# A change to a kernel

A Trainium2 kernel in raw Bass. Each change is traced through the code before it is run; then its result is given, and at the end why.

## The inputs

From the reference program:

~~~python
D_MODEL = 1024
BATCH = 1
SEQ = 512
DEPTH = 2
N_MIXERS = 2
N_A = (DEPTH + 1) // 2
N_B = DEPTH // 2
EPS = 1e-6
M_HEADS = 8
M_DV = D_MODEL // M_HEADS
M_DK = M_DV // 2
M_CHUNK = 128
GATE_CAP = 15.0
A_IN = 2 * M_HEADS * M_DK + 2 * D_MODEL + 2 * M_HEADS
G_CHUNK = 128
G_FFN = 4 * D_MODEL
G_HALF = G_FFN // 2
G_GROUP = 128
G_GROUPS = G_HALF // G_GROUP
FFN_HIDDEN = 4 * D_MODEL
DEPTH_2 = 1
Q_BLOCK = 128
H_A = 8
QK_NOPE = 128
QK_ROPE = 64
V_DIM = 128
Q_LORA = 256
KV_LORA = 128
ROPE_THETA = 10000.0
H_B = 16
KV_B = 4
GROUP = H_B // KV_B
HD_B = 64
WINDOW = 128
NUM_BUCKETS = 32
MAX_DISTANCE = 128
D_FF = 2816
CONV_W = 3
W_IN_SIZES = (Q_LORA, KV_LORA + QK_ROPE, H_B * HD_B, KV_B * HD_B, KV_B * HD_B, D_MODEL, D_MODEL)
W_IN_COLS = sum(W_IN_SIZES)
W_IN_SPLITS = tuple(int(s) for s in np.cumsum(W_IN_SIZES)[:-1])
_drawn_inputs = setup_inputs
def setup_inputs(seed=0):
    out = dict(first_inputs(seed))
    for name, value in second_inputs(seed + 1).items():
        if name != "x":
            out[name + "_2"] = value
    return out
def setup_inputs(seed=0):
    import zlib
    import numpy as np
    out = dict(_drawn_inputs(seed))
    spreads = {}
    factors = {'b_b_in': 7.853,
     'b_ln_g': 3.307,
     'b_ln_b': 8.0,
     'norm1_g_2': 5.248,
     'q_a_norm_g_2': 8.0,
     'kv_a_norm_g_2': 8.0,
     'sinks_2': 8.0,
     'conv_b_2': 19.99,
     'norm2_g_2': 7.882}
    for name, (base, spread) in spreads.items():
        noise = np.random.default_rng([zlib.crc32(name.encode()), seed]).standard_normal(out[name].shape)
        drawn = base * np.exp(spread * noise) if base else spread * noise
        out[name] = __import__('jax').numpy.asarray(drawn.astype(out[name].dtype))
    for name, factor in factors.items():
        out[name] = (out[name] * factor).astype(out[name].dtype)
    return out
~~~

## The kernel

This version passes the check below. Parts that the changes do not touch are left out, as marked.

~~~python
import math
from contextlib import ExitStack
import numpy as np
import concourse.bass as bass
from concourse import mybir
F32 = mybir.dt.float32
F32R = mybir.dt.float32r
I32 = mybir.dt.int32
ALU = mybir.AluOpType
ACT = mybir.ActivationFunctionType
AX = mybir.AxisListType.X
P = 128
S = 512
D = 1024
KB = D // P
NC = S // P
EPS = 1e-6
HID = 4 * D
HEADS = 8
# ... lines 20 to 23 left out
QL, KVL, ROPE = 256, 128, 64
WH, WKV, WD, SPAN = 16, 4, 64, 384
W_IN2 = QL + KVL + ROPE + WH * WD + 2 * WKV * WD + 2 * D
DFF = 2816
FB = DFF // P
# ... lines 29 to 34 left out
COL, at = {}, 0
# ... lines 36 to 40 left out
PHASES = [("a_in", 12, 2), ("a_out", 4, 2), ("ffn0", 32, 2), ("b_in", 16, 2), ("b_out", 8, 2), ("ffn1", 32, 2),
          ("in2", 8, 2), ("low", 4, 7), ("gates", 8, 2), ("out2", 4, 2), ("conv", 34, 2)]
LOW = [6, 6, 8, 8]
CONV = [(0, 8), (8, 8), (16, 6)]
T0, N0, t, n = {}, {}, 0, 0
for name, tiles, blocks in PHASES:
    T0[name], N0[name] = t, n
    t, n = t + tiles, n + tiles * blocks
TOTAL_Q = n // 4
NORMS = [("x0", 8), ("q_lat", 2), ("kv_lat", 1), ("fin", 1)]
NI = {name: i for i, (name, _) in enumerate(NORMS)}
SQ0 = {name: sum(k for _, k in NORMS[:i]) for i, (name, _) in enumerate(NORMS)}
BOUNDS = {"a_out": 0, "ffn0": 1, "b_out": 2, "ffn1": 3, "out2": 4}
G0 = {"ffn0": 0, "ffn1": HID // P}
GHI0 = {"ffn0": 4, "ffn1": HID // P + 8}
PAIRS = {name: 4 * i for i, name in enumerate(["a_out last", "ffn0 first", "ffn0 last", "b_out last", "ffn1 first",
                                               "ffn1 last", "in2 first", "out2 last"])}
NEXT = {"a_out": "ffn0", "ffn0": "b_in", "b_out": "ffn1", "ffn1": "in2", "out2": "conv"}
# ... lines 59 to 66 stand in the diff
PI_PARTS = [6.28125, math.floor((TWO_PI - 6.28125) * 2 ** 20) / 2 ** 20]
PI_PARTS.append(TWO_PI - sum(PI_PARTS))
PI_IN = float(np.nextafter(np.float32(math.pi), np.float32(0)))
def program(nc, A, out):
    ctx = ExitStack()
    with ctx:
        base = (nc.sbuf_base + 31) // 32 * 32
        place = {}
        def region(name, nbytes):
            place[name] = region.at
            region.at += nbytes
        region.at = base
        for name, kb in (("X", 16), ("H", 32), ("G", 32), ("U", 32), ("Y", 16), ("RAW", 16), ("WHI", 16),
                         ("WLO", 16), ("AD", 8), ("T", 8), ("S2", 4), ("C", 4)):
            region(name, kb * 1024)
        region("M", nc.sbuf_usable_end - region.at)
        def at(name, reg, shape, dt=F32, off=0):
            return nc.alloc_sbuf_tensor_at(name, shape, dt, offset=place[reg] + off)
# ... lines 85 to 92 left out
        def sem(name):
            if name not in sems:
                sems[name] = ctx.enter_context(nc.semaphore(name))
            return sems[name]
        X = at("x_res", "X", [P, KB, S])
# ... lines 98 to 105 left out
        ada_raw = at("ada_raw", "AD", [P, KB, 256])
# ... lines 107 to 119 left out
        V = sm("vcols", [P, NCOL])
# ... lines 121 to 129 left out
        bank = [ctx.enter_context(nc.psum_tensor(f"bank{i}", [P, S], F32)) for i in range(8)]
# ... lines 131 to 134 left out
        t5_dram = nc.dram_tensor("t5_rows", (WH, P, 512), F32).ap()
# ... lines 136 to 168 left out
        gw_raw, gw_hi, gw_lo = (at(n, "Y", [P, KB, P], dt, i * 4096)
                                for i, (n, dt) in enumerate((("gw_raw", F32), ("gw_hi", F32R), ("gw_lo", F32R))))
        C_bd = at("C_bd", "C", [P, 4, 256])
        kw = at("kw", "S2", [P, 4 * P])
        s8, lf8, b8, m8 = (at(n, "T", [8, S], F32, i * 2048) for i, n in enumerate(("s8", "lf8", "b8", "m8")))
        nm8, em8 = (at(n, "S2", [8, S], F32, i * 2048) for i, n in enumerate(("nm8", "em8")))
# ... lines 175 to 178 left out
        lnb_bc = at("lnb_bc", "AD", [P, 2 * D])
# ... lines 180 to 184 left out
        qb = at("qb", "G", [P, KB, S])
        kb = at("kb", "G", [P, 2, S], F32, 16384)
        vb = at("vb", "G", [P, NC, 256], F32, 20480)
# ... lines 188 to 195 left out
        kbs = at("kb_swapped", "G", [P, 2, S], F32, 24576)
# ... lines 197 to 199 left out
        gate_t = at("gate_t", "U", [P, 8, S], F32, 16384)
        vl = at("v_lat", "Y", [P, NC, D])
        qr = at("qr", "AD", [P, 4, S])
        cos = at("cos", "C", [P, S])
        sin = at("sin", "C", [P, S], F32, 2048)
        rt = [at(f"rope_tmp{i}", "S2", [P, S], F32, i * 2048) for i in range(2)]
        pos_i = at("pos_i", "Y", [P, S], I32)
        pos_f = at("pos_f", "Y", [P, S], F32, 2048)
        ang_i = at("ang_i", "Y", [P, S], I32, 4096)
# ... lines 209 to 215 stand in the diff
        soft = sm("soft", [P, 4, 8])
        x_out = at("x_out", "Y", [P, NC, D])
        def by_part(ap):
            x = ap[:, 0:1536].rearrange("p (k h d) -> p k h d", k=2, h=4)
            return x[:, :, :, 0:P], x[:, :, :, P:P + ROPE]
        def parts(ap):
            x = ap[:, 0:1536].rearrange("p (k n) -> p k n", k=2)
            return (x[:, :, 0:4 * P].rearrange("p k (h d) -> p k h d", h=4),
                    x[:, :, 4 * P:768].rearrange("p k (h d) -> p k h d", h=4))
        def r3(slot, kc=KB):
            return raw[slot][:, 0:kc * 256].rearrange("p (k n) -> p k n", k=kc)
        def cols(w, c0, n):
            return w.rearrange("(k p) n -> p k n", p=P)[:, :, bass.ds(c0, n)]
# ... lines 229 to 234 left out
        def _(sp):
            sp.dma_start(cst[:], A["cst"]).then_inc(sem("cst_in"), 16)
            for i, rows in enumerate(ROWS):
                r = 0
                for name, n in rows:
                    names = "abcd"[:len(A[name].shape)]
                    src = A[name].rearrange(" ".join(names) + " -> (" + " ".join(names) + ")")
                    src = src.rearrange("(r p) -> r p", p=P)
                    r0 = P if (name, n) == ("conv_w_2", 4) else 0
                    sp.dma_start(rows_sb[i][r:r + n, :], src[r0:r0 + n, :]).then_inc(sem("rows_in"), 16)
                    r += n
            xt = A["x"].rearrange("a (c p) d -> p (a c) d", p=P)
            for c in range(NC):
                sp.dma_start(x_tok[:, c, :], xt[:, c, :]).then_inc(sem("x_in"), 16)
            for a in range(ADA_HEAD):
                sp.dma_start(ada_head[a][:], cols(A["ada_w"][0], a * 256, 256)).then_inc(sem(f"ada_head{a // 2}"), 16)
            def tile_in(slot, dst, src, t):
                if t is not None:
                    sp.wait_ge(sem("split_done"), t - 1)
                sp.dma_start(dst, src).then_inc(sem(f"tile_in{slot}"), 16)
            w = A["a_w_in"][0]
            for s in range(2):
                tile_in(s, r3(s), cols(w, s * 256, 256), None)
# ... lines 258 to 262 left out
            for i in range(2):
                sp.dma_start(gw_raw[:, :, 32 * i:32 * i + 8], cols(w, A_IN - 16 + 8 * i, 8)).then_inc(sem("gates_in"), 16)
# ... lines 265 to 283 left out
            sp.dma_start(relb[:], A["rel_bias_2"]).then_inc(sem("t5_in"), 16)
            sp.dma_start(onehot[:], A["onehot"]).then_inc(sem("t5_in"), 16)
            sp.dma_start(bandm[:], A["bandm"]).then_inc(sem("t5_in"), 16)
            ffn(0, T0["ffn0"])
            n_tiles(A["b_w_in"][0], T0["b_in"], 2, 2 * D)
            sp.wait_ge(sem("h_ready1"), 8 * BOUNDS["ffn0"] + 1)
            sp.dma_start(bin_bc[:], row_bc(A["b_b_in"][:, 2 * D:4 * D])).then_inc(sem("bin_in"), 16)
            n_tiles(A["b_w_in"][0], T0["b_in"] + 2, 6, 2 * D + 512)
# ... lines 292 to 294 left out
            sp.dma_start(lng_bc[:], row_bc(A["b_ln_g"])).then_inc(sem("sgu_in"), 16)
            sp.dma_start(lnb_bc[:], row_bc(A["b_ln_b"])).then_inc(sem("sgu_in"), 16)
            sp.dma_start(ws_raw[:], A["b_ws"][0].rearrange("g t s -> t g s")).then_inc(sem("sgu_in"), 16)
            n_tiles(A["b_w_in"][0], T0["b_in"] + 8, 8)
            sp.wait_ge(sem("ln_scaled"), NC)
            sp.dma_start(bs_bc[:].rearrange("p g t -> p (g t)"), row_bc(A["b_bs"])).then_inc(sem("bs_in"), 16)
            w2 = A["b_w_out"][0].rearrange("(g r) n -> r g n", r=D)
            for g in range(2):
                for j in range(4):
                    tile_in(j % 2, r3(j % 2), cols(w2[:, g, :], j * 256, 256), T0["b_out"] + 4 * g + j)
            ffn(1, T0["ffn1"])
            w, t0 = A["w_in_2"][0], T0["in2"]
            tile_in(0, r3(0), cols(w, 0, 256), t0)
            tile_in(1, r3(1)[:, :, 0:192], cols(w, QL, 192), t0 + 1)
            for half in range(2):
                sp.wait_ge(sem(f"h_ready{half}"), 8 * BOUNDS["ffn1"] + 8)
            sp.dma_start(pos_i[:], row_bc(A["positions_2"])).then_inc(sem("second_in"), 16)
            sp.dma_start(sink[:], row_bc(A["sinks_2"])).then_inc(sem("second_in"), 16)
            n_tiles(w, t0 + 2, 6, QL + KVL + ROPE)
            t0 = T0["low"]
            for i in range(2):
                src = cols(A["w_q_b_2"][0], i * 768, 768)
                tile_in(i, raw[i][:, 0:1536].rearrange("p (k n) -> p k n", k=2), src, t0 + i)
            for i in range(2):
                tile_in(i, raw[i][:, 0:1024], A["w_kv_b_2"][0][:, i * 1024:i * 1024 + 1024], t0 + 2 + i)
            def gate_tile(g):
                half, j = GATE_TILES[g]
                tile_in(g % 2, r3(g % 2), cols(w, GATE0 + half * D + j * 256, 256), T0["gates"] + g)
            for g in range(2):
                gate_tile(g)
            sp.wait_ge(sem("evac3"), N0["in2"] // 4 + 2)
            sp.dma_start(krope[64:128], krope[0:64]).then_inc(sem("krope_in"), 16)
            sp.wait_ge(sem("block_done"), N0["low"] + sum(LOW))
            for i in range(2):
                sp.dma_start(kbs[64 * i:64 * i + 64], kb[64 - 64 * i:128 - 64 * i]).then_inc(sem("kbs_in"), 16)
# ... lines 330 to 346 stand in the diff
            for b0, nb in CONV:
                def ups(i, b0=b0, t0=t0):
                    for s in range(2):
                        tile_in(s, r3(s), cols(A["w_up_2"][0], 256 * i + b0 * P + s * DFF, 256), t0 + 2 * i + s)
                loop(sp, nb // 2, ups)
                t0 += nb
                for j in range(4):
                    src = down[:, b0:b0 + nb, j * 256:j * 256 + 256]
                    tile_in(j % 2, r3(j % 2, nb), src, t0 + j)
# ... lines 356 to 362 left out
        def _(pe):
            def evacuated(bk, q):
                pe.wait_ge(sem(f"evac{bk}"), q + 1)
            def tile(t, s, q, hi, lo, kc=KB, tok=False, ready=None):
# ... lines 367 to 369 left out
                for b in range(2):
                    evacuated(2 * s + b, q)
                    for half in range(2 if tok else 1):
                        for k in range(kc):
# ... lines 374 to 381 left out
                            else:
                                bs = slice(b * P, b * P + P)
                                ab = [(wh[:, k, bs], hi[:, k]), (wh[:, k, bs], lo[:, k]), (wl[:, k, bs], hi[:, k])]
                                o = bank[2 * s + b][:]
                            for j, (x, y) in enumerate(ab):
                                mm = pe.matmul(o, x, y, start=(k == 0 and j == 0), stop=(k == kc - 1 and j == 2))
                    mm.then_inc(sem("block_done"), 1)
# ... lines 389 to 436 left out
            def pair(t, q, hi, lo, ready=None, between=None, within=None):
                for half in range(2):
                    hs = slice(half * HALF, half * HALF + HALF)
                    for m in range(4):
# ... lines 441 to 455 left out
                        mm.then_inc(sem("block_done" if half else "half_done"), 1)
# ... lines 457 to 629 left out
            pe.matmul(bank[6][0:WH, :], relb[:], onehot[:], start=True, stop=True).then_inc(sem("t5_mm"), 1)
# ... lines 631 to 656 left out
            for half in range(2):
                for s in range(2):
# ... lines 659 to 676 left out
                    mm.then_inc(sem("block_done"), 1)
# ... lines 678 to 723 left out
            def low(s, t, jobs, ready):
# ... lines 725 to 727 left out
                for triples, kc in jobs:
# ... lines 729 to 733 left out
                    mm.then_inc(sem("block_done"), 1)
# ... lines 735 to 757 left out
            def la_scores(u):
# ... lines 759 to 761 left out
                r = slice(64 * (h % 2), 64 * (h % 2) + 64)
                cs = slice(c * P, c * P + P)
                pe.matmul(bank[4 + u % 4][:], qn[:, h, cs], kn[:, h, :], start=True, stop=False)
                pe.matmul(bank[4 + u % 4][:], qr[r, h // 2, cs], krope[r, 0, :], start=False, stop=True)\
                    .then_inc(sem("att_s"), 1)
            def turn(base, u, probs, blocks):
                pe.wait_ge(sem("att_p"), base + u + 1)
                if u >= 2:
                    pe.wait_ge(sem("att_pt"), base + u - 1)
                for k in range(blocks):
                    mm = pe.transpose(bank[2 + u % 2][:, k * P:k * P + P], probs[:, k * P:k * P + P], ident)
                mm.then_inc(sem("att_turned"), 1)
            def la_pv(u):
                h, c = u // NC, u % NC
                pe.wait_ge(sem("att_pt"), u + 1)
                if c == 0 and h >= 2:
                    pe.wait_ge(sem("la_o"), h - 1)
                for k in range(NC):
                    mm = pe.matmul(bank[h % 2][:, c * P:c * P + P], vl[:, k, h * P:h * P + P],
                                   pt[u % 4][:, k * P:k * P + P], start=(k == 0), stop=(k == NC - 1))
                mm.then_inc(sem("att_pv"), 1)
            units = HEADS * NC
            for u in range(units + LA_LAG + 2):
                if u < units:
                    la_scores(u)
                if LA_LAG + 2 <= u:
# ... lines 788 to 817 stand in the diff
                s = g % 2
                if k == 0:
                    if b == 0:
                        pe.wait_ge(sem("split_done"), T0["gates"] + g + 1)
                    if i:
                        last = N0["gates"] + i - 1
                        pe.wait_ge(sem(f"evac{last % 4}"), last // 4 + 2)
                wh, wl = (w[s][:].rearrange("p (k n) -> p k n", k=KB)[:, k, b * P:b * P + P] for w in (w_hi, w_lo))
                for j, (x, y) in enumerate([(wh, h_hi[:, k]), (wh, h_lo[:, k]), (wl, h_hi[:, k])]):
                    mm = pe.matmul(bank[7][:], x, y, start=(k == 0 and j == 0), stop=(k == KB - 1 and j == 2))
# ... lines 828 to 847 stand in the diff
            boundary("out2", t0 + 2, q0 + 1, h_hi, h_lo)
            def result_turn(b):
                o = bank[4 + b % 4 if b < 7 else 4]
                pe.wait_ge(sem("res_ready"), b + 1)
                if b >= 4:
                    pe.wait_ge(sem("out_copied"), b - 3 if b < 7 else 5)
                for c in range(NC):
                    mm = pe.transpose(o[:, c * P:c * P + P], X[:, b, c * P:c * P + P], ident)
                mm.then_inc(sem("res_turned"), 1)
            t0, q0 = T0["conv"], N0["conv"] // 4
            for b0, nb in CONV:
                def ups(i, t0=t0, q0=q0, b0=b0):
                    for s in range(2):
                        tile(t0 + 2 * i + s, s, q0 + i, h_hi, h_lo, ready=h_halves("out2") if s == 0 and b0 == 0 else None)
                loop(pe, nb // 2, ups)
                t0, q0 = t0 + nb, q0 + nb // 2
                for j in range(4):
                    if b0 + nb == FB and j == 3:
                        for b in range(4):
                            result_turn(b)
                    tile(t0 + j, j % 2, q0 + j // 2, g_hi, g_lo, kc=nb, ready=[(sem("conv_g"), b0 + 2)] if j == 0 else None)
# ... lines 869 to 875 left out
        def _(act):
            def done(s, b, q):
                act.wait_ge(sem("block_done"), 4 * q + 2 * s + b + 1)
            def w_split(u, s, n):
                act.wait_ge(sem(f"tile_in{s}"), 16 * (u + 2))
                act.wait_ge(sem("block_done"), n)
                act.activation(w_hi[s][:], raw[s][:], ACT.Copy).then_inc(sem("hi_done"), 1)
            def step_end(u, s, q):
                w_split(u, s, 4 * q + 2 * s + 2)
            def ada_in(a, layer, piece):
                act.wait_ge(sem("ada_summed"), a)
                act.dma_start(ada_raw[:], cols(A["ada_w"][layer], piece * 256, 256)).then_inc(sem("ada_in"), 16)
            def h_split(shift):
                for b in range(KB):
                    act.wait_ge(sem("hs_ready"), b + 1)
                    act.activation(h_hi[:, b], T[b % 4][:], ACT.Identity, bias=mods[:, shift + b:shift + b + 1])\
# ... lines 892 to 962 left out
            for s in range(2):
                act.wait_ge(sem(f"tile_in{s}"), 16)
# ... lines 965 to 967 left out
            def a_in(i, kind, i0):
                for s in range(2):
                    q = i + i0
                    for b in range(2):
# ... lines 972 to 984 left out
                        x.then_inc(sem(f"evac{2 * s + b}"), 1)
# ... lines 986 to 988 left out
            def gate_step(t):
# ... lines 990 to 1001 left out
                if t == 5:
# ... lines 1003 to 1005 left out
                    act.activation(b8[:], b8[:], ACT.Ln, bias=1.0).then_inc(sem("gate_funcs"), 1)
                if t == 8:
# ... lines 1008 to 1010 left out
                    act.activation(s_old8[:], s_old8[:], ACT.Exp).then_inc(sem("gate_funcs"), 1)
                if t == 11:
                    act.wait_ge(sem("gate_args"), 3)
                    act.activation(w_k[:], w_k[:], ACT.Exp).then_inc(sem("gate_funcs"), 1)
# ... lines 1015 to 1020 left out
            for c in range(-1, NC):
# ... lines 1022 to 1024 left out
                for hg in range(2 if c + 1 < NC else 0):
                    act.wait_ge(sem("m_a"), 2 * c + hg + 3)
                    act.activation(T[hg][:], T[hg][:], ACT.Exp).then_inc(sem("m_e"), 1)
# ... lines 1028 to 1040 left out
            act.dma_start(t5_dram, bandm[:].unsqueeze(1).broadcast_to([WH, P, 512])).then_inc(sem("t5_out"), 16)
            def ffn(name, ada, shift):
                u0, q0 = T0[name] // 2, N0[name] // 4
                def hidden(m, j, ready, hs=slice(0, S), out_of=None, evac=True):
# ... lines 1045 to 1047 left out
                    if evac:
                        r.then_inc(sem(f"evac{m}"), 1)
# ... lines 1050 to 1053 left out
                def group(g, ada=ada, last=False, first=False):
                    if first:
                        for half in range(2):
                            for m in range(4):
                                ready = ((sem("block_done"), 4 * q0 + m + 1) if half
# ... lines 1059 to 1062 left out
                    for j in range(2 if first else 0, 6 if last else 8):
# ... lines 1064 to 1066 left out
                        if j < 4:
                            for b in range(2):
                                act.wait_ge(sem("ffn_g"), G0[name] + 8 * g + 2 * j + b + 1)
                                hidden(2 * s + b, j, (sem("block_done"), 4 * q + 2 * s + b + 1))
# ... lines 1071 to 1080 left out
            def v_gelu(i, s, b):
                m = 2 * s + b
                act.wait_ge(sem(f"evac{m}"), q0 + i + 2)
# ... lines 1084 to 1095 left out
            def b_in_u(i):
                for s in range(2):
                    for b in range(2):
                        m = 2 * s + b
                        done(s, b, q0 + 4 + i)
                        act.activation(u_T[:, bass.ds(4 * i + m, 1), :].rearrange("p a n -> p (a n)"), bank[m][:],
                                       ACT.Gelu, bias=V[:, bass.ds(COL["b_b_in"] + 4 * i + m, 1)])\
                           .then_inc(sem(f"evac{m}"), 1)
# ... lines 1104 to 1118 left out
            for i in range(4):
                for s in range(2 if i else 0):
                    for b in range(2):
                        done(s, b, q0 + i)
                        m = 2 * s + b
                        src, scale = bank[m][:], 1.0
                        if i < 3:
                            dst, scale = qb[:, 4 * (i - 1) + m], WD ** -0.5
# ... lines 1127 to 1130 left out
                        act.activation(dst, src, ACT.Copy, scale=scale).then_inc(sem(f"evac{m}"), 1)
# ... lines 1132 to 1134 left out
                    act.wait_ge(sem(f"tile_in{s}"), 16 * (u0 + i + 2))
# ... lines 1136 to 1144 left out
                if i == 0:
                    for half in range(2):
                        hs = slice(half * HALF, half * HALF + HALF)
                        for m in range(4):
# ... lines 1149 to 1152 left out
                            rows = slice(0, 64 if m == 3 else P)
                            dst = [qlat[:, 0], qlat[:, 1], ckv[:, 0], krope[0:64, 0]][m]
                            x = act.activation(dst[:, hs], bank[4 * half + m][rows, hs], ACT.Copy)
                            if half:
                                x.then_inc(sem(f"evac{m}"), 1)
# ... lines 1158 to 1160 left out
                    for j, x in enumerate([qlat[:, 0], qlat[:, 1], ckv[:, 0]]):
# ... lines 1162 to 1165 left out
            n, u0 = N0["low"], T0["low"] // 2
            for t, blocks in enumerate(LOW):
                for j in range(blocks):
                    act.wait_ge(sem("block_done"), n + 1)
# ... lines 1170 to 1175 left out
                    act.activation(dst, bank[n % 4][:], ACT.Copy).then_inc(sem(f"evac{n % 4}"), 1)
                    n += 1
                w_split(u0 + t // 2, t % 2, n)
            scale = (P + ROPE) ** -0.5
            def turned_out(base, v, n):
                act.wait_ge(sem("att_turned"), base + v + 1)
                if v >= 4:
                    act.wait_ge(sem("att_pv"), base + v - 3)
                act.activation(pt[v % 4][:, 0:n], bank[2 + v % 2][:, 0:n], ACT.Copy).then_inc(sem("att_pt"), 1)
            units = HEADS * NC
            for u in range(units + LA_LAG):
                if u < units:
                    act.wait_ge(sem("la_max"), u + 1)
                    if u >= 4:
                        act.wait_ge(sem("att_turned"), u - 3)
                    act.activation(T[u % 4][:], bank[4 + u % 4][:], ACT.Exp, bias=soft[:, 0, u % 8:u % 8 + 1], scale=scale,
# ... lines 1192 to 1221 stand in the diff
            u0, q0 = T0["out2"] // 2, N0["out2"] // 4
            for i in range(2):
                y_squares(i, [X[:, 2 * i + b] for b in range(2)])
                step_end(u0, i, q0)
            boundary("out2", u0 + 1, q0 + 1, [X[:, b] for b in range(4, KB)], None)
            def result_copy(b):
                act.wait_ge(sem("res_turned"), b + 1)
                act.activation(x_out[:, :, b * P:b * P + P],
                               bank[4 + b % 4 if b < 7 else 4][:].rearrange("p (c n) -> p c n", c=NC), ACT.Copy)\
                   .then_inc(sem("out_copied"), 1)
            u0, q0 = T0["conv"] // 2, N0["conv"] // 4
            for gi, (b0, nb) in enumerate(CONV):
                def ups(i, u0=u0, q0=q0, b0=b0):
                    for s in range(2):
                        for b in range(2):
                            m = 2 * s + b
                            done(s, b, q0 + i)
                            act.wait_ge(sem("conv_g"), 2 * i + b0 + b + 1)
                            j = s * FB + b0 + 2 * i + b
                            act.activation(T[m][:], bank[m][:], ACT.Identity,
                                           bias=V[:, bass.ds(COL["conv_b_2"] + j, 1)],
                                           scale=V[:, bass.ds(COL["conv_w_2"] + 2 * FB + j, 1)]).then_inc(sem("conv_mid"), 1)
                        if s == 0:
                            for b in range(2):
                                act.wait_ge(sem(f"evac{b}"), q0 + i + 2)
                                act.activation(T[b][:], T[b][:], ACT.Silu).then_inc(sem("conv_silu"), 1)
                        else:
                            for b in range(2):
                                act.wait_ge(sem("conv_prod"), b0 + 2 * i + b + 1)
                                act.activation(g_hi[:, bass.ds(2 * i + b, 1), :].rearrange("p a n -> p (a n)"),
# ... lines 1252 to 1268 left out
            for c in (1, 3):
                act.activation(x_out[:, c], x_out[:, c], ACT.Copy, scale=rstd[:, c:c + 1]).then_inc(sem("out_normed1"), 1)
        @block.vector
        def _(dve):
            def done(s, b, q):
                dve.wait_ge(sem("block_done"), 4 * q + 2 * s + b + 1)
            def w_rest(u, s):
                dve.wait_ge(sem("hi_done"), 2 * u + s + 3)
                dve.tensor_tensor(w_lo[s][:], raw[s][:], f32(w_hi[s][:]), ALU.subtract).then_inc(sem("split_done"), 1)
# ... lines 1278 to 1297 left out
            def diagonal(name, dg=diag):
                dve.wait_ge(sem("pow_done"), NI[name] + 1)
                dve.tensor_tensor(dg[:].rearrange("p (c t) -> p c t", c=NC), ident.unsqueeze(1).broadcast_to([P, NC, P]),
                                  rstd[:].unsqueeze(2).broadcast_to([P, NC, P]), ALU.mult).then_inc(sem("diag_ready"), 1)
            def make_h(gain, shift):
                dve.wait_ge(sem("rs_ready"), 1)
                def rest(b):
                    dve.wait_ge(sem("hi_ready"), b + 1)
                    dve.scalar_tensor_tensor(h_lo[:, b], T[b % 4][:], mods[:, shift + b:shift + b + 1], f32(h_hi[:, b]),
                                             ALU.add, ALU.subtract).then_inc(sem("h_ready"), 1)
# ... lines 1308 to 1313 left out
            def boundary(name, q, y, add, y_gain_, gain, shift):
# ... lines 1315 to 1317 left out
                def y_out(half, m):
# ... lines 1319 to 1327 left out
                    if half == 0:
                        i.then_inc(sem(f"evac{m}"), 1)
# ... lines 1330 to 1424 left out
            def y_block(s, b, q, y, add, squared=False, first=False, last=False):
                done(s, b, q)
                m = 2 * s + b
                if add:
                    dve.tensor_tensor(y, y, bank[m][:], ALU.add).then_inc(sem(f"evac{m}"), 1)
                else:
                    dve.tensor_copy(y, bank[m][:]).then_inc(sem(f"evac{m}"), 1)
# ... lines 1432 to 1442 left out
            for b in range(4):
                dve.sem_inc(sem(f"evac{b}"), 1)
# ... lines 1445 to 1470 left out
            def a_in(i, i0=0, gate=False):
                for s in range(2):
# ... lines 1473 to 1476 left out
                    if gate:
                        for b in range(2):
                            m = 2 * s + b
                            dve.wait_ge(sem(f"evac{m}"), i + i0 + 2)
# ... lines 1481 to 1484 left out
            def gate_step(t):
                if t == 1:
                    dve.wait_ge(sem("gw_hi"), 1)
                    dve.tensor_scalar(b_gates[:], b_gates[:], 1.0 / CAP, None, ALU.mult)
                    dve.tensor_tensor(gw_lo[:], gw_raw[:], f32(gw_hi[:]), ALU.subtract).then_inc(sem("gw_split"), 1)
# ... lines 1490 to 1544 left out
            def decay(c):
# ... lines 1546 to 1549 left out
                if c < NC - 1:
                    dve.tensor_tensor(kw[:].rearrange("p (h d) -> p h d", h=8), k_tok[:, c].rearrange("p (h d) -> p h d", h=8),
                                      w_k[:, c].unsqueeze(2).broadcast_to([P, 8, DK]), ALU.mult).then_inc(sem("m_kw"), 1)
# ... lines 1553 to 1576 left out
            for c in range(NC):
# ... lines 1578 to 1626 left out
                for hg in range(2):
                    dve.wait_ge(sem("m_hi"), 2 * c + hg + 1)
                    dve.tensor_tensor(h_lo[:, hg:8:2, cs], v4(T[2 + hg]), f32(h_hi[:, hg:8:2, cs]),
                                      ALU.subtract).then_inc(sem("mix_out"), 1)
# ... lines 1631 to 1640 left out
            dve.tensor_tensor(bandm[:], bank[6][0:WH, :], bandm[:], ALU.add).then_inc(sem("t5_row"), 1)
# ... lines 1642 to 1697 left out
            def v_biased(i, m):
                bias = bin_bc[:, bass.ds((2 * i + m // 2) * 256, 256)].unsqueeze(1).broadcast_to([P, 2, 256])
                dve.tensor_tensor(T[m][:].rearrange("p (c n) -> p c n", c=2),
                                  bank[m][:].rearrange("p (c n) -> p c n", c=2), bias, ALU.add)\
                   .then_inc(sem(f"evac{m}"), 1)
            dve.drain()
            for b in range(2):
                for s in range(2):
                    dve.wait_ge(sem("block_done"), 4 * q0 + 2 * b + s + 1)
# ... lines 1707 to 1741 left out
            for j in range(4):
                dve.wait_ge(sem("ws_turned"), j + 1)
                dve.tensor_tensor(w_sT[:, 4 * j:4 * j + 4, :], v4(bank[4 + j]),
                                  keep01.unsqueeze(1).broadcast_to([P, 4, P]), ALU.mult).then_inc(sem("ws_masked"), 1)
            w_rest(u0 + 7, 0)
            dve.wait_ge(sem("bs_in"), 16)
            def sgu_rest(g):
                dve.wait_ge(sem("sgu_hi"), g + 1)
                dve.tensor_tensor((h_lo if g < 8 else g_lo)[:, g % 8], u_T[:, g], f32((h_hi if g < 8 else g_hi)[:, g % 8]),
                                  ALU.subtract).then_inc(sem("sgu_split"), 1)
# ... lines 1752 to 1806 left out
            for j in range(3):
# ... lines 1808 to 1810 left out
                dve.tensor_tensor(o, x, f32(hi), ALU.subtract).then_inc(sem("lat_split"), 1)
            for s in range(2):
                dve.wait_ge(sem("hi_done"), T0["low"] + s + 1)
                for x, y, hi in zip(parts(w_lo[s]), by_part(raw[s]), parts(w_hi[s])):
                    dve.tensor_tensor(x, y, f32(hi), ALU.subtract)
# ... lines 1816 to 1826 left out
            scale = (P + ROPE) ** -0.5
            units = HEADS * NC
            for u in range(units + LA_LAG + 4):
                i = u % 8
                if u < units:
                    dve.wait_ge(sem("att_s"), u + 1)
                    dve.tensor_reduce(soft[:, 0, i:i + 1], bank[4 + u % 4][:], AX, ALU.max)
                    dve.drain()
                    dve.tensor_scalar(soft[:, 0, i:i + 1], soft[:, 0, i:i + 1], -scale, None, ALU.mult)\
                       .then_inc(sem("la_max"), 1)
                if 1 <= u <= units:
                    v, i = u - 1, (u - 1) % 8
                    dve.wait_ge(sem("la_exp"), v + 1)
                    dve.reciprocal(soft[:, 2, i:i + 1], soft[:, 1, i:i + 1])
                    dve.drain()
                    dve.tensor_scalar(T[v % 4][:], T[v % 4][:], soft[:, 2, i:i + 1], None, ALU.mult).then_inc(sem("att_p"), 1)
                v = u - LA_LAG - 3
                if v >= 0 and v % NC == NC - 1:
                    h = v // NC
# ... lines 1846 to 1896 stand in the diff
                dve.scalar_tensor_tensor(h_lo[:, b], mix[:, b], 0.5, f32(h_hi[:, b]), ALU.mult, ALU.subtract)\
                   .then_inc(sem("mixed"), 1)
            u0, q0 = T0["out2"] // 2, N0["out2"] // 4
            for i in range(2):
                for b in range(2):
                    y_block(i, b, q0, X[:, 2 * i + b], True, True, i == b == 0)
                w_rest(u0, i)
            boundary("out2", q0 + 1, [X[:, b] for b in range(4, KB)], True, None, col("norm2_g_2", 0, 8), None)
            u0, q0 = T0["conv"] // 2, N0["conv"] // 4
            for gi, (b0, nb) in enumerate(CONV):
                def ups(i, u0=u0, q0=q0, b0=b0):
                    for s in range(2):
                        for b in range(2):
                            m = 2 * s + b
                            j = s * FB + b0 + 2 * i + b
                            dve.wait_ge(sem("conv_mid"), 2 * b0 + 4 * i + m + 1)
                            w0 = V[:, bass.ds(COL["conv_w_2"] + j, 1)]
                            w2 = V[:, bass.ds(COL["conv_w_2"] + 4 * FB + j, 1)]
                            dve.scalar_tensor_tensor(T[m][:, 1:S], bank[m][:, 0:S - 1], w0, T[m][:, 1:S], ALU.mult, ALU.add)
                            dve.drain()
                            dve.scalar_tensor_tensor(T[m][:, 0:S - 1], bank[m][:, 1:S], w2, T[m][:, 0:S - 1],
                                                     ALU.mult, ALU.add).then_inc(sem(f"evac{m}"), 1)
                        if s == 1:
                            dve.drain()
                            for b in range(2):
                                dve.wait_ge(sem("conv_silu"), b0 + 2 * i + b + 1)
                                dve.tensor_tensor(T[2 + b][:], T[b][:], T[2 + b][:], ALU.mult).then_inc(sem("conv_prod"), 1)
                            for b in range(2):
                                dve.wait_ge(sem("conv_hi"), b0 + 2 * i + b + 1)
                                gh, gl = (x[:, bass.ds(2 * i + b, 1), :].rearrange("p a n -> p (a n)") for x in (g_hi, g_lo))
                                dve.tensor_tensor(gl, T[2 + b][:], f32(gh), ALU.subtract).then_inc(sem("conv_g"), 1)
# ... lines 1928 to 1947 left out
        def _(pool):
# ... lines 1949 to 1951 left out
            def boundary(name, t):
# ... lines 1953 to 1958 left out
                def w_rest(s):
                    pool.wait_ge(sem("hi_done"), t + s + 1)
                    pool.tensor_tensor(w_lo[s][:], raw[s][:], f32(w_hi[s][:]), ALU.subtract).then_inc(sem("split_done"), 1)
# ... lines 1962 to 1980 left out
            for s in range(2):
                pool.wait_ge(sem("hi_done"), s + 1)
                pool.tensor_tensor(w_lo[s][:], raw[s][:], f32(w_hi[s][:]), ALU.subtract).then_inc(sem("split_done"), 1)
# ... lines 1984 to 1993 left out
            for b in range(4):
                pool.wait_ge(sem(f"evac{b}"), N0["b_out"] // 4 + 1)
# ... lines 1996 to 2041 left out
~~~

## The check

Each version is built for the chip and then run in the instruction-level simulator with its race detector on. The run must end, and the outputs must be finite and agree with the reference within bounds. A version can fail by a data race, a semaphore race, a deadlock, NaN or inf, wrong values, a read of memory that it has not written, or a refusal by the build. The simulator fills memory that was never written with NaN and refuses most reads of bytes that still belong to an earlier tile.

## Change 1, to the kernel above

~~~diff
--- before.py
+++ after.py
@@ -59,8 +59,13 @@
 HALF = S // 2
 ADA_HEAD = 8
 ADA_BY_PE = (3,)
-LA_LAG, WA_LAG = 2, 7
+LA_LAG, WA_LAG = 2, 4
 WA0 = HEADS * NC
+WA_PAIRS = WH * NC // 2
+def wa_span(c):
+    return list(range(max(0, c - 1), min(NC, c + 2)))
+def wa_keys(c):
+    return len(wa_span(c)) * P
 GATE_TILES = [(half, j) for j in range(4) for half in (1, 0)]
 GATE0 = QL + KVL + ROPE + WH * WD + 2 * WKV * WD
 TWO_PI = 2 * math.pi
@@ -209,7 +214,7 @@
         ang_k = at("ang_k", "Y", [P, S], F32, 6144)
         ang_r = at("ang_r", "Y", [P, S], F32, 8192)
         ang_c = at("ang_c", "Y", [P, S], F32, 10240)
-        w_bias = [at(f"w_bias{i}", "AD", [P, SPAN], F32, i * 2048) for i in range(2)]
+        w_bias = [at(f"w_bias{i}", "AD", [P, SPAN], F32, i * 2048) for i in range(4)]
         pt = rt + [at(f"probs_t{i}", "C", [P, S], F32, i * 2048) for i in range(2)]
         wa_p = at("wa_p", "Y", [P, 8, S])
         sink = sm("sink", [P, WH])
@@ -330,17 +335,19 @@
             for g in range(2, 4):
                 gate_tile(g)
             sp.wait_ge(sem("la_o"), HEADS)
-            for h in range(WH):
-                if h >= 2:
-                    sp.wait_ge(sem("wa_biased"), 4 * (h - 1))
-                skew = bass.AP(tensor=t5_dram.tensor, offset=h * P * 512 + 127, ap=[[511, P], [1, SPAN]])
-                sp.dma_start(w_bias[h % 2][:], skew).then_inc(sem(f"bias_in{h % 2}"), 16)
-                if h % 2 and h >= 3:
-                    g = 4 + (h - 3) // 2
+            for j in range(WH // 2):
+                if j >= 2:
+                    sp.wait_ge(sem("wa_biased"), 2 * NC * (j - 1))
+                for h in (2 * j, 2 * j + 1):
+                    skew = bass.AP(tensor=t5_dram.tensor, offset=h * P * 512 + 127, ap=[[511, P], [1, SPAN]])
+                    sp.dma_start(w_bias[h % 4][:], skew).then_inc(sem(f"bias_in{j % 2}"), 16)
+                if j >= 2:
+                    g = j + 2
                     if g < 8:
                         gate_tile(g)
                     else:
                         tile_in(g % 2, r3(g % 2), cols(A["w_out_2"][0], (g - 8) * 256, 256), T0["out2"] + g - 8)
+            tile_in(0, r3(0), cols(A["w_out_2"][0], 512, 256), T0["out2"] + 2)
             tile_in(1, r3(1), cols(A["w_out_2"][0], 768, 256), T0["out2"] + 3)
             down = A["w_down_2"][0].rearrange("(k p) n -> p k n", p=P)
             t0 = T0["conv"]
@@ -788,30 +795,27 @@
                     la_pv(u - LA_LAG - 2)
                 if LA_LAG <= u < units + LA_LAG:
                     turn(0, u - LA_LAG, T[(u - LA_LAG) % 4], NC)
-            def wa_span(c):
-                return list(range(max(0, c - 1), min(NC, c + 2)))
-            def wa_scores(u):
-                h, c = u // NC, u % NC
-                if u >= 3:
-                    pe.wait_ge(sem("wa_biased"), u - 2)
-                kv = h // 4
-                r = slice(64 * (h % 2), 64 * (h % 2) + 64)
-                keys = (kb if kv % 2 == h % 2 else kbs)[r, kv // 2, :]
-                ks = wa_span(c)
-                n = len(ks) * P
-                pe.matmul(bank[4 + u % 3][:, 0:n], qb[r, h // 2, c * P:c * P + P], keys[:, ks[0] * P:ks[0] * P + n],
-                          start=True, stop=True).then_inc(sem("att_s"), 1)
-            def wa_pv(u):
-                h, c = u // NC, u % NC
-                pe.wait_ge(sem("att_pt"), WA0 + u + 1)
-                if c == 0 and h >= 4 and h % 2 == 0:
-                    pe.wait_ge(sem("wa_o"), h // 2 - 1)
-                r0 = 64 * (h % 2)
-                kv, ks = h // 4, wa_span(c)
-                for i, k in enumerate(ks):
-                    mm = pe.matmul(bank[(h // 2) % 2][r0:r0 + 64, c * P:c * P + P], vb[:, k, kv * 64:kv * 64 + 64],
-                                   pt[u % 4][:, i * P:i * P + P], start=(i == 0), stop=(i == len(ks) - 1))
-                mm.then_inc(sem("att_pv"), 1)
+            def wa_scores(p):
+                j, c = p // NC, p % NC
+                if p >= 1:
+                    pe.wait_ge(sem("wa_biased"), 2 * p - 1)
+                kv, ks = j // 2, wa_span(c)
+                for i in range(2):
+                    r = slice(64 * i, 64 * i + 64)
+                    keys = (kb if kv % 2 == i else kbs)[r, kv // 2, :]
+                    pe.matmul(bank[4 + (2 * p + i) % 3][:, 0:wa_keys(c)], qb[r, j, c * P:c * P + P],
+                              keys[:, ks[0] * P:ks[0] * P + wa_keys(c)], start=True, stop=True).then_inc(sem("att_s"), 1)
+            def wa_pv(p):
+                j, c = p // NC, p % NC
+                pe.wait_ge(sem("att_pt"), WA0 + 2 * p + 2)
+                if c == 0 and j >= 2:
+                    pe.wait_ge(sem("wa_o"), j - 1)
+                kv, ks = j // 2, wa_span(c)
+                for n, k in enumerate(ks):
+                    for i in range(2):
+                        mm = pe.matmul(bank[j % 2][64 * i:64 * i + 64, c * P:c * P + P], vb[:, k, kv * 64:kv * 64 + 64],
+                                       pt[(2 * p + i) % 4][:, n * P:n * P + P], start=(n == 0), stop=(n == len(ks) - 1))
+                mm.then_inc(sem("att_pv"), 2)
             def gate_step_k(n):
                 i, k = n // KB, n % KB
                 g, b = i // 2, i % 2
@@ -828,20 +832,18 @@
                 if k == KB - 1:
                     mm.then_inc(sem("block_done"), 1)
             pe.wait_ge(sem("kbs_in"), 32)
-            units = WH * NC
             pe.wait_ge(sem("la_o"), HEADS)
-            for u in range(units + WA_LAG + 2):
-                if u < units:
-                    wa_scores(u)
-                if WA_LAG + 2 <= u:
-                    wa_pv(u - WA_LAG - 2)
-                if u < units:
-                    gate_step_k(2 * u)
-                if WA_LAG <= u < units + WA_LAG:
-                    v = u - WA_LAG
-                    turn(WA0, v, wa_p[:, v % 8], len(wa_span(v % NC)))
-                if u < units:
-                    gate_step_k(2 * u + 1)
+            for p in range(WA_PAIRS + WA_LAG + 1):
+                if WA_LAG <= p < WA_PAIRS + WA_LAG:
+                    for v in (2 * (p - WA_LAG), 2 * (p - WA_LAG) + 1):
+                        turn(WA0, v, wa_p[:, v % 8], len(wa_span(v // 2 % NC)))
+                if p < WA_PAIRS:
+                    wa_scores(p)
+                if WA_LAG + 1 <= p:
+                    wa_pv(p - WA_LAG - 1)
+                if p < WA_PAIRS:
+                    for n in range(4):
+                        gate_step_k(4 * p + n)
             t0, q0 = T0["out2"], N0["out2"] // 4
             for i in range(2):
                 tile(t0 + i, i % 2, q0 + i // 2, h_hi, h_lo, ready=[(sem("mixed"), 0)] if i == 0 else None)
@@ -1192,30 +1194,29 @@
                                    accum_out=soft[:, 1, u % 8:u % 8 + 1]).then_inc(sem("la_exp"), 1)
                 if u >= LA_LAG:
                     turned_out(0, u - LA_LAG, S)
-            units = WH * NC
             act.wait_ge(sem("la_o"), HEADS)
-            for u in range(4, units + WA_LAG):
-                h, c = u // NC - 1, u % NC
-                if c == 0 and u <= units:
-                    i = u // NC - 1
-                    n = N0["gates"] + i
-                    act.wait_ge(sem("block_done"), n + 1)
-                    if i >= 8:
-                        act.wait_ge(sem("gate_used"), 2 * (i // 4 - 2) + i % 2 + 1)
-                    act.activation(gate_t[:, i % 8], bank[7][:], ACT.Tanh, scale=0.5).then_inc(sem(f"evac{n % 4}"), 1)
-                    if i % 2:
-                        w_split((T0["gates"] + i // 2) // 2, i // 2 % 2, n + 1)
-                if u >= WA_LAG:
-                    turned_out(WA0, u - WA_LAG, 256 if (u - WA_LAG) % NC in (0, NC - 1) else SPAN)
-                if h < WH and c == 0:
-                    act.wait_ge(sem("wa_max"), h + 1)
-                    i0 = 4 * (h % 2)
-                    for k in range(NC):
-                        n, i = 256 if k in (0, NC - 1) else SPAN, i0 + k
-                        act.activation(wa_p[:, i, 0:n], wa_p[:, i, 0:n], ACT.Exp, bias=soft[:, 0, i:i + 1],
-                                       accum_out=soft[:, 1, i:i + 1])
-                    act.activation(soft[:, 3, i0:i0 + 4], soft[:, 0, i0:i0 + 4], ACT.Exp, bias=sink[:, h:h + 1])
-                    act.drain().then_inc(sem("wa_exp"), 1)
+            for p in range(WA_PAIRS + WA_LAG):
+                if p >= WA_LAG:
+                    for v in (2 * (p - WA_LAG), 2 * (p - WA_LAG) + 1):
+                        turned_out(WA0, v, wa_keys(v // 2 % NC))
+                if p % 2 == 0 or p >= WA_PAIRS:
+                    continue
+                i = p // 2
+                act.wait_ge(sem("wa_max"), i + 1)
+                i0 = 4 * (i % 2)
+                for k in range(4):
+                    n = wa_keys(2 * (i % 2) + k // 2)
+                    act.activation(wa_p[:, i0 + k, 0:n], wa_p[:, i0 + k, 0:n], ACT.Exp, bias=soft[:, 0, i0 + k:i0 + k + 1],
+                                   accum_out=soft[:, 1, i0 + k:i0 + k + 1])
+                act.activation(soft[:, 3, i0:i0 + 4], soft[:, 3, i0:i0 + 4], ACT.Exp)
+                act.drain().then_inc(sem("wa_exp"), 1)
+                n = N0["gates"] + i
+                act.wait_ge(sem("block_done"), n + 1)
+                if i >= 8:
+                    act.wait_ge(sem("gate_used"), 2 * (i // 4 - 2) + i % 2 + 1)
+                act.activation(gate_t[:, i % 8], bank[7][:], ACT.Tanh, scale=0.5).then_inc(sem(f"evac{n % 4}"), 1)
+                if i % 2:
+                    w_split((T0["gates"] + i // 2) // 2, i // 2 % 2, n + 1)
             for b in range(KB):
                 act.wait_ge(sem("mix_ready"), b + 1)
                 act.activation(h_hi[:, b], mix[:, b], ACT.Copy, scale=0.5).then_inc(sem("mix_hi"), 1)
@@ -1846,51 +1847,58 @@
                     dve.wait_ge(sem("att_pv"), v + 1)
                     dve.tensor_copy(mix[:, h], bank[h % 2][:]).then_inc(sem("la_o"), 1)
             dve.wait_ge(sem("second_in"), 32)
-            units = WH * NC
-            for u in range(units + WA_LAG + 4):
-                h, c = u // NC, u % NC
-                if u < units:
-                    n, b0 = 256 if c in (0, NC - 1) else SPAN, P if c == 0 else 0
-                    dve.wait_ge(sem("att_s"), WA0 + u + 1)
-                    dve.wait_ge(sem(f"bias_in{h % 2}"), 16 * (h // 2 + 1))
-                    if u >= 8:
-                        dve.wait_ge(sem("att_turned"), WA0 + u - 7)
-                    dve.tensor_tensor(wa_p[:, u % 8, 0:n], bank[4 + u % 3][:, 0:n], w_bias[h % 2][:, b0:b0 + n], ALU.add)\
-                       .then_inc(sem("wa_biased"), 1)
-                if u < units and c == NC - 1:
-                    i0 = 4 * (h % 2)
+            dve.tensor_scalar(sink[:], sink[:], -1.0, None, ALU.mult)
+            for p in range(WA_PAIRS + WA_LAG + 2):
+                j, c = p // NC, p % NC
+                if p < WA_PAIRS:
+                    n, b0 = wa_keys(c), P if c == 0 else 0
+                    dve.wait_ge(sem(f"bias_in{j % 2}"), 32 * (j // 2 + 1))
+                    for i in range(2):
+                        u = 2 * p + i
+                        dve.wait_ge(sem("att_s"), WA0 + u + 1)
+                        if u >= 8:
+                            dve.wait_ge(sem("att_turned"), WA0 + u - 7)
+                        dve.tensor_tensor(wa_p[:, u % 8, 0:n], bank[4 + u % 3][:, 0:n],
+                                          w_bias[(2 * j + i) % 4][:, b0:b0 + n], ALU.add).then_inc(sem("wa_biased"), 1)
+                if p < WA_PAIRS and p % 2:
+                    i0 = 4 * (p // 2 % 2)
                     dve.drain()
-                    dve.tensor_reduce(soft[:, 0, i0:i0 + 4:3], wa_p[:, i0:i0 + 4:3, 0:256], AX, ALU.max)
-                    dve.tensor_reduce(soft[:, 0, i0 + 1:i0 + 3], wa_p[:, i0 + 1:i0 + 3, 0:SPAN], AX, ALU.max)
+                    for k in range(2):
+                        n, i = wa_keys(p - 1 + k & 3), i0 + 2 * k
+                        dve.tensor_reduce(soft[:, 0, i:i + 2], wa_p[:, i:i + 2, 0:n], AX, ALU.max)
+                    sinks, v = (sink[:, 2 * j:2 * j + 2].unsqueeze(1).broadcast_to([P, 2, 2]),
+                                [soft[:, k, i0:i0 + 4].rearrange("p (c h) -> p c h", c=2) for k in range(4)])
                     dve.drain()
-                    dve.tensor_scalar(soft[:, 0, i0:i0 + 4], soft[:, 0, i0:i0 + 4], sink[:, h:h + 1], -1.0, ALU.max,
-                                      ALU.mult).then_inc(sem("wa_max"), 1)
-                if 1 <= h <= WH and c == 2:
-                    i0 = 4 * ((h - 1) % 2)
-                    dve.wait_ge(sem("wa_exp"), h)
+                    dve.scalar_tensor_tensor(v[0], v[0], -1.0, sinks, ALU.mult, ALU.min)
+                    dve.drain()
+                    dve.tensor_tensor(v[3], v[0], sinks, ALU.subtract).then_inc(sem("wa_max"), 1)
+                if p % 2 == 0 and 2 <= p <= WA_PAIRS:
+                    b = p // 2 - 1
+                    i0 = 4 * (b % 2)
+                    dve.wait_ge(sem("wa_exp"), b + 1)
                     dve.tensor_tensor(soft[:, 1, i0:i0 + 4], soft[:, 1, i0:i0 + 4], soft[:, 3, i0:i0 + 4], ALU.add)
                     dve.drain()
                     dve.reciprocal(soft[:, 2, i0:i0 + 4], soft[:, 1, i0:i0 + 4])
                     dve.drain()
-                    for k in range(NC):
-                        n, i = 256 if k in (0, NC - 1) else SPAN, i0 + k
+                    for k in range(4):
+                        n, i = wa_keys(2 * (b % 2) + k // 2), i0 + k
                         dve.tensor_scalar(wa_p[:, i, 0:n], wa_p[:, i, 0:n], soft[:, 2, i:i + 1], None, ALU.mult)\
                            .then_inc(sem("att_p"), 1)
-                v = u - WA_LAG - 3
-                if v >= 0 and v % (2 * NC) == 2 * NC - 1:
-                    b = v // (2 * NC)
+                v = p - WA_LAG - 1
+                if v >= 0 and v % NC == 0 and v:
+                    b = v // NC - 1
                     ib = 4 * (b // 2) + b % 2
                     n = N0["gates"] + ib + 2
                     dve.wait_ge(sem(f"evac{n % 4}"), n // 4 + 2)
                     g_b, g_a = gate_t[:, ib % 8], gate_t[:, (ib + 2) % 8]
                     dve.scalar_tensor_tensor(mix[:, b], g_a, 1.0, mix[:, b], ALU.add, ALU.mult)
-                    dve.wait_ge(sem("att_pv"), WA0 + v + 1)
+                    dve.wait_ge(sem("att_pv"), WA0 + 2 * v)
                     dve.scalar_tensor_tensor(g_b, g_b, 1.0, bank[b % 2][:], ALU.add, ALU.mult).then_inc(sem("wa_o"), 1)
                     dve.drain()
                     dve.tensor_tensor(mix[:, b], mix[:, b], g_b, ALU.add).then_inc(sem("mix_ready"), 1)
                     dve.drain().then_inc(sem("gate_used"), 1)
-                if 10 <= u and (u - 10) % 8 == 0 and (u - 10) // 8 < 8:
-                    g = (u - 10) // 8
+                if 5 <= p and (p - 5) % 4 == 0 and (p - 5) // 4 < 8:
+                    g = (p - 5) // 4
                     w_rest((T0["gates"] + g) // 2, g % 2)
             for b in range(KB):
                 dve.wait_ge(sem("mix_hi"), b + 1)
~~~

### Trace

1. The diff, hunk by hunk.
 - Constants: `WA_LAG` 7→4, now counted in pairs. `WA_PAIRS` = 32, `wa_span` moves to module level, and `wa_keys` is new there.
 - `w_bias`: four tiles instead of two in AD, at 0, 2048, 4096 and 6144.
 - SP: loop over j, two bias DMAs per `bias_in{j%2}`. The `w_out_2` tile 2 load moves after the loop.
 - PE: `wa_scores(p)` uses banks 4–6. `wa_pv(p)` interleaves two half-bank groups in bank j%2 and adds 2 to `att_pv`. The loop order changes.
 - ACT: exp per block of two pairs, sink exp in place in `soft[:,3]`, tanh of bank 7 every odd p.
 - DVE: sink negated, bias per pair, max/normalise per block, mixing at v = p-5, `w_rest` at p = 5, 9, ….

2. Space in AD. The last tile ends at 6144+1536 = 7680 of 8192 bytes. Does the upper half still hold `qr`? `qr` fills all 8 KiB, and its last readers are the la_scores matmuls. SP waits `la_o` >= HEADS before any bias DMA, and the last `la_o` follows every `att_pv`, so those readers are finished. Omitted lines could name other AD tiles; the printed ones show no other live user.

3. Bias semaphore. For j=0,1 there is no wait. For j=2 SP waits `wa_biased` >= 8, which is all 8 units of j=0, the last users of slots 0 and 1. For j=7 it waits 48, which frees j=5's slots. DVE waits 32*(j//2+1), so both DMAs must land in full. Could j+2 fill j's count? It is issued only after DVE has passed j's wait, so the count is unambiguous.

4. Score banks. Unit u uses bank 4+u%3. At p=1 PE waits `wa_biased` >= 1: u=2 takes fresh bank 6, and u=3 takes bank 4, freed by u=0. At p=16 the wait is 31: u=33 needs unit 30, which is count 31, and u=32 needs 30. The two matmuls of a pair use row tiles 0:64 and 64:128. The Trainium skill's PSUM page forbids different row tiles in one bank at once; 2p%3 and (2p+1)%3 always differ, as do the neighbouring units across pairs.

5. Does interleaving in `wa_pv` destroy a partial sum? Both groups issue start at n=0 in one bank. The PSUM page states that a first matmul clears bits over the bank × the quadrants it writes. Rows 0:64 are quadrants 0–1 and rows 64:128 are quadrants 2–3, so the groups are independent. Starting c=1 clears bits of c=0, whose sum is already complete. Both are K=128, so only column tiles differ.

6. `pt` slots and the +2. ACT `turned_out` for v=2q waits `att_pv` >= 32+2q-3. Pair q-3 leaves 32+2q-4, so pair q-2 must finish, which frees both slots. v=2q+1 needs 2q-2, which is also met exactly. The mixing wait at p=9 (v=8) is 32+16?

7. Correction of step 6: at p=9, v=4, so b=0 and the wait is 32+8, which is pairs 0–3, all of j=0. At p=37, v=32, b=7, wait 32+64, posted at PE iteration 36, its last. The DVE range of 38 includes p=37. Is an increment of 2 on a matmul legal? The Trainium skill says compute semaphores increment by 1, without describing a refusal; this remains a small build risk.

8. Transpose path. Block b covers units 4b..4b+3. DVE normalises block b at p=2b+2, PE turns pair p-4 at p. For p=4, block 0 is normalised at DVE p=2, which needs scores 2, already issued. For p=5, pair 1 also comes from p=2. At p=4 DVE overwrites slot 0 (u=8) after `att_turned` >= 33; PE issues that turn before scores 4, so no cycle forms. Last: turn of pair 31 at p=35 uses block 15, normalised at DVE p=32, allowed by `2 <= p <= WA_PAIRS`.

9. ACT order. At p=5 it turns out pair 1, then waits `wa_max` 3 (DVE p=5), then `block_done` for gate block 2, whose steps 16–23 end at PE p=5. PE p=5 needs `att_pt` of pair 0 only, given at ACT p=4. At p=31 gate block 15 closes likewise. For i=8 the `gate_used` wait is 1, from DVE p=9, against ACT p=17. For i=12 it is 3, from DVE p=17, against ACT p=25.

10. Gate weights. T0["gates"]=116. `w_rest` for g at p=4g+5 waits for the hi split at ACT p=4g+3, and PE first uses that tile g+2 at p=4g+8. ACT's split waits for the block that ends tile g, so the overwrite of w_hi and w_lo is ordered. SP loads tiles 4–7 at j=2–5, out tiles 0 and 1 at j=6 and 7, tiles 2 and 3 after. Out tile 1 waits for the split of gate tile 7 (DVE p=25), before ACT p=31 needs it. Bias j=7 needs out tile 0's wait (DVE p=21) first, and is used at p=28. Tile 3's wait is met by the last `w_rest`, p=33.

11. Sink arithmetic. `sink` is negated after `second_in` 32, with drains before its first read. min(-max, -sink) gives -m; subtracting -sink gives sink-m; ACT exponentiates it. Slot order i0+2c+h matches broadcast [P,2,2]. Do the two dependent DVE ops see fresh values? A drain lies between the reductions, the min and the subtract. `wa_keys(p-1+k & 3)` parses as (p-1+k)&3: p=3 gives chunks 2 and 3, widths 384 and 256, as written.

12. Reuse of `soft`. Block i's max at p=2i+1 overwrites block i-2's entries after DVE has waited for `wa_exp` of block i-1 at p=2i. ACT's sums overwrite entries that DVE read at p=2i-2, ordered by `wa_max`.

13. Bank reuse for output: pv of j=2 at PE p=13 waits `wa_o` >= 1 from DVE p=9. `gate_t` pairs (ib, ib+2) match; block 15 is ready at ACT p=31 before p=37.

14. Weighing. No race, cycle or wrong index was found. The riskiest new access is the interleaved pair of accumulation groups in bank j%2, closed by the rows `64 * i:64 * i + 64` lying in separate quadrants. The residual doubt is the builder's view of an increment of 2 and unseen AD users. The forecast is that the kernel passes.

Verdict before the run: it passes the check (chance of passing: 84 in 100).

### Result

The version passed the check. It also gave the right result on a Trainium2 chip.

## Why change 1 passed

A near version failed with a data race:

~~~text
PsumBankConflict: PSUM bank conflict (core 0): PE WRITE(bank4) and the earlier PE WRITE(bank4) both use PSUM bank 4, partitions 0-31, and nothing orders them: the earlier instruction is PE instruction #7808 and engine PE is only synchronized with PE instructions through #7807. PSUM collision: two Tensor Engine matmuls from different row tiles (stationary operands at SBUF partitions 0 and 64, tiling mode 64x128) write the same PSUM bank quadrant (partitions 0-127 and 0-127) without ordering. The PE array runs different row tiles of one tiling mode concurrently; on trn2 this is NRT error 1004 (PSUM_COLLISION) at 4 or more fp32 columns per matmul and silently wrong sums at 1-2 columns.
[cut]
~~~

From that version to this one:

~~~diff
--- before.py
+++ after.py
@@ -798,5 +798,5 @@
             def wa_scores(p):
                 j, c = p // NC, p % NC
-                if p >= 2:
+                if p >= 1:
                     pe.wait_ge(sem("wa_biased"), 2 * p - 1)
                 kv, ks = j // 2, wa_span(c)
~~~

The tightest place is score bank reuse. Unit u writes `bank[4 + (2 * p + i) % 3]`, with i=0 on SBUF rows 0:64 and i=1 on rows 64:128. Unit 3, in pair 1, therefore returns to bank 4, which unit 0 wrote from the other row tile.

`if p >= 1:` with `pe.wait_ge(sem("wa_biased"), 2 * p - 1)` makes pair 1 wait for count 1. DVE posts that count when it has read unit 0 out of bank 4, and it reads only after `att_s` for unit 0. Later pairs follow: unit 2p+1 needs unit 2p-2, count 2p-1.

The near version had `if p >= 2:`, so pair 1 issued with no such wait. Its message reports two matmuls with stationary operands at partitions 0 and 64 writing bank 4, with nothing ordering them. The pair is likely units 0 and 3; the message does not name them. The same gap would also let unit 3 overwrite scores DVE had not read. The kernel before the change had `if u >= 3:` with `wa_biased` at u-2, which covered unit 3.

The deciding rule, that different row tiles may not write one bank quadrant at once, stands in the Trainium skill's PSUM page and in the message.

The trace in hindsight. Step 4 decided it: it took "unit 3" back to bank 4 at p=1, found the wait of 1 met by unit 0, and named the row-tile rule. The final weighing put the interleaved groups of `wa_pv` first instead, whose closure by separate quadrants in step 5 also holds.

One figure is false: step 6 puts v=8 and a wait of 32+16 at p=9, and step 7 corrects it to v=4 and 32+8. 

Step 2 rested partly on unseen users of AD, and step 7 left the increment of 2 on a matmul open. The pass and the right result on the chip settle that this increment is accepted here, and that no unseen AD user spoiled this run.

To carry over. When a guard on bank reuse is rewritten from units to pairs, list the bank of each unit in the first pairs and check that the first reuse already waits, above all where the two units of a pair sit on different row tiles.
